# A change to a kernel

A Trainium2 kernel in raw Bass for eight cores. Each change is traced through the code before it is run; then its result is given, and at the end why.

## The inputs

From the reference program:

~~~python
D_MODEL = 1024
BATCH = 8
SEQ = 2048
DEPTH = 1
HEAD_DIM = 64
A_HEADS = 8
A_KV_HEADS = 2
B_HEADS = 8
B_KV_HEADS = 2
A_WIDTH = A_HEADS * HEAD_DIM
A_KV_WIDTH = A_KV_HEADS * HEAD_DIM
B_WIDTH = B_HEADS * HEAD_DIM
B_KV_WIDTH = B_KV_HEADS * HEAD_DIM
WINDOW = 128
BLOCK = 128
GRID_W = 64
ROPE_THETA = 10000.0
QK_EPS = 1e-6
LN_EPS = 1e-5
DN_ALPHA = (2.0 * DEPTH) ** 0.25
DN_BETA = (8.0 * DEPTH) ** -0.25
IN_SPLITS = (A_WIDTH, A_KV_WIDTH, A_KV_WIDTH, A_WIDTH,
             B_WIDTH, B_KV_WIDTH, B_KV_WIDTH, B_WIDTH,
             D_MODEL, D_MODEL)
IN_WIDTH = sum(IN_SPLITS)
IN_OFFSETS = tuple(int(v) for v in np.cumsum(IN_SPLITS)[:-1])
V_COLUMNS = (2, 6)
kernel_name = "hybrid_gated_window_axial_gqa_deepnorm"
def setup_inputs(seed: int = 0) -> dict:
    key = jax.random.key(seed)
    ks = jax.random.split(key, 12)
    x = jax.random.normal(ks[0], (BATCH, SEQ, D_MODEL), jnp.float32)
    col_scale = jnp.concatenate([
        jnp.full((w,), DN_BETA if i in V_COLUMNS else 1.0, jnp.float32)
        for i, w in enumerate(IN_SPLITS)])
    w_in = jax.random.normal(ks[1], (DEPTH, D_MODEL, IN_WIDTH), jnp.float32) * (D_MODEL ** -0.5) * col_scale
    b_gate = 0.02 * jax.random.normal(ks[2], (DEPTH, 2 * D_MODEL), jnp.float32)
    sink_a = 0.5 * jax.random.normal(ks[3], (DEPTH, A_HEADS), jnp.float32)
    qnorm_b = 1.0 + 0.02 * jax.random.normal(ks[4], (DEPTH, HEAD_DIM), jnp.float32)
    knorm_b = 1.0 + 0.02 * jax.random.normal(ks[5], (DEPTH, HEAD_DIM), jnp.float32)
    w_proj_a = jax.random.normal(ks[6], (DEPTH, A_WIDTH, D_MODEL), jnp.float32) * (A_WIDTH ** -0.5) * DN_BETA
    w_proj_b = jax.random.normal(ks[7], (DEPTH, B_WIDTH, D_MODEL), jnp.float32) * (B_WIDTH ** -0.5) * DN_BETA
    w_out = jax.random.normal(ks[8], (DEPTH, D_MODEL, D_MODEL), jnp.float32) * (D_MODEL ** -0.5) * DN_BETA
    ln_g = 1.0 + 0.02 * jax.random.normal(ks[9], (DEPTH, D_MODEL), jnp.float32)
    ln_b = 0.02 * jax.random.normal(ks[10], (DEPTH, D_MODEL), jnp.float32)
    return {"x": x, "w_in": w_in, "b_gate": b_gate, "sink_a": sink_a, "qnorm_b": qnorm_b,
            "knorm_b": knorm_b, "w_proj_a": w_proj_a, "w_proj_b": w_proj_b, "w_out": w_out,
            "ln_g": ln_g, "ln_b": ln_b}
~~~

## The kernel

This version passes the check below.

~~~python
import contextlib
import numpy as np
import concourse.bass as bass
import concourse.mybir as mybir
from concourse.bass_utils import run_bass_kernel_spmd
F32 = mybir.dt.float32
BF16 = mybir.dt.bfloat16
F32R = mybir.dt.float32r
AF = mybir.ActivationFunctionType
ALU = mybir.AluOpType
SEQ = 2048
DM = 1024
QK_EPS = 1e-6
LN_EPS = 1e-5
DN_ALPHA = 2.0 ** 0.25
ENGS = ("pe", "act", "dve", "pool", "sp")
DMA_POOL = {"sp": 12, "pool": 12, "act": 4}
class Op:
    __slots__ = ("idx", "eng", "fn", "dma", "deps", "signal", "cnt", "pos", "dsem", "dval")
    def __init__(self, idx, eng, fn, dma):
        self.idx = idx
        self.eng = eng
        self.fn = fn
        self.dma = dma
        self.deps = ()
        self.signal = False
        self.cnt = 0
        self.pos = 0
        self.dsem = None
        self.dval = 0
class Sched:
    def __init__(self, nc):
        self.nc = nc
        self.ops = []
        self.last_w = {}
        self.rd_eng = {}
        self.rd_dma = {}
    def op(self, eng, fn, reads=(), writes=(), dma=False):
        o = Op(len(self.ops), eng, fn, dma)
        deps = set()
        for r in reads:
            w = self.last_w.get(r)
            if w is not None:
                deps.add(w)
            if r[0] == "PS":
                deps.update(v for q, v in self.rd_eng.get(r, {}).items() if q != eng)
        for k in writes:
            w = self.last_w.get(k)
            if w is not None:
                deps.add(w)
            deps.update(self.rd_eng.get(k, {}).values())
            deps.update(self.rd_dma.get(k, ()))
        o.deps = tuple(sorted(deps))
        for r in reads:
            if dma:
                self.rd_dma.setdefault(r, []).append(o.idx)
            else:
                self.rd_eng.setdefault(r, {})[eng] = o.idx
        for k in writes:
            self.last_w[k] = o.idx
            self.rd_eng[k] = {}
            self.rd_dma[k] = []
        self.ops.append(o)
        return o
    def _need_sync(self, p, o):
        if p.eng == o.eng and not o.dma:
            if p.eng == "pe":
                return False
            if o.pos - p.pos > 8:
                return False
        return True
    def emit(self, es):
        nc = self.nc
        ops = self.ops
        streams = {e: [] for e in ENGS}
        for o in ops:
            o.pos = len(streams[o.eng])
            streams[o.eng].append(o)
        for o in ops:
            for d in o.deps:
                p = ops[d]
                if p.dma:
                    continue
                if self._need_sync(p, o):
                    p.signal = True
        for e in ENGS:
            c = 0
            for o in streams[e]:
                if o.dma:
                    continue
                if o.signal:
                    c += 1
                o.cnt = c
        esem = {e: es.enter_context(nc.semaphore(f"es_{e}")) for e in ("pe", "act", "dve", "pool")}
        dsems = {q: [es.enter_context(nc.semaphore(f"ds_{q}{i}")) for i in range(n)]
                 for q, n in DMA_POOL.items()}
        for q, n in DMA_POOL.items():
            k = 0
            for o in streams[q]:
                if o.dma:
                    o.dsem = (q, k % n)
                    o.dval = 16 * (k // n + 1)
                    k += 1
        def run_stream(e, engobj):
            waited = {}
            def wait(semkey, sem, val):
                if waited.get(semkey, 0) >= val:
                    return
                waited[semkey] = val
                engobj.wait_ge(sem, val)
            for o in streams[e]:
                for d in o.deps:
                    p = ops[d]
                    if p.dma:
                        wait(("d",) + p.dsem, dsems[p.dsem[0]][p.dsem[1]], p.dval)
                    elif self._need_sync(p, o):
                        wait(("e", p.eng), esem[p.eng], p.cnt)
                if o.dma:
                    sem = dsems[o.dsem[0]][o.dsem[1]]
                    if o.dval > 16:
                        wait(("d",) + o.dsem, sem, o.dval - 16)
                    o.fn(engobj).then_inc(sem, 16)
                else:
                    ins = o.fn(engobj)
                    if o.signal:
                        ins.then_inc(esem[e], 1)
            if e in DMA_POOL:
                last = {}
                for o in streams[e]:
                    if o.dma:
                        last[o.dsem] = o.dval
                for k, v in last.items():
                    wait(("d",) + k, dsems[k[0]][k[1]], v)
        block = es.enter_context(nc.Block())
        @block.sync
        def _(eng):
            run_stream("sp", eng)
        @block.tensor
        def _(eng):
            run_stream("pe", eng)
        @block.scalar
        def _(eng):
            run_stream("act", eng)
        @block.vector
        def _(eng):
            run_stream("dve", eng)
        @block.gpsimd
        def _(eng):
            run_stream("pool", eng)
def build_program():
    nc = bass.Bass("TRN2", target_bir_lowering=False)
    d_xT = nc.dram_tensor("xT", [4, 128, 4096], F32, kind="ExternalInput").ap()
    d_x = nc.dram_tensor("x", [SEQ, DM], F32, kind="ExternalInput").ap()
    d_ws = nc.dram_tensor("ws", [128, 8192], F32, kind="ExternalInput").ap()
    d_wg = nc.dram_tensor("wg", [7, 128, 4096], F32, kind="ExternalInput").ap()
    d_wpa = nc.dram_tensor("wpa", [128, 4096], F32, kind="ExternalInput").ap()
    d_wpb = nc.dram_tensor("wpb", [128, 4096], F32, kind="ExternalInput").ap()
    d_wo = nc.dram_tensor("wo", [128, 8192], F32, kind="ExternalInput").ap()
    d_cvec = nc.dram_tensor("cvec", [128, 20], F32, kind="ExternalInput").ap()
    d_gqk = nc.dram_tensor("gqk", [128, 128], F32, kind="ExternalInput").ap()
    d_lng = nc.dram_tensor("lng", [128, DM], F32, kind="ExternalInput").ap()
    d_lnb = nc.dram_tensor("lnb", [128, DM], F32, kind="ExternalInput").ap()
    d_cs = nc.dram_tensor("cs", [128, 1024], F32, kind="ExternalInput").ap()
    d_bias = nc.dram_tensor("biasA", [128, 8 * 384], F32, kind="ExternalInput").ap()
    d_ident = nc.dram_tensor("ident", [128, 128], F32, kind="ExternalInput").ap()
    d_out = nc.dram_tensor("out", [SEQ, DM], F32, kind="ExternalOutput").ap()
    with contextlib.ExitStack() as es:
        def sb(name, shape, dt):
            return es.enter_context(nc.sbuf_tensor(name, shape, dt))
        XT = sb("XT", [128, 4, 8, 512], BF16)
        SZR = sb("SZ", [128, 4096], F32)
        QB = sb("QB", [128, 4, 4, 512], BF16)
        KB = sb("KB", [128, SEQ], BF16)
        VX = sb("VX", [128, 16, 256], BF16)
        ONES = sb("ONES", [128, 32], BF16)
        WROT = sb("WROT", [128, 2, 8, 512], BF16)
        WR = sb("WR", [128, 8192], F32)
        PT = sb("PT", [128, 6, 2, 512], BF16)
        G = sb("G", [128, 5, 512], F32)
        O = sb("O", [128, 2, 512], F32)
        R = sb("R", [128, 2, 512], F32)
        TR = sb("TR", [128, 2, 256], F32)
        D = sb("D", [128, 2, 2, 8], F32)
        QA = sb("QA", [128, 2, 4, 512], BF16)
        KA = sb("KA", [128, SEQ], BF16)
        BIASC = sb("BIASC", [128, 8, 768], BF16)
        T = sb("T", [128, 4096], F32)
        LNG = sb("LNG", [128, DM], F32)
        LNB = sb("LNB", [128, DM], F32)
        CV = sb("CV", [128, 20], F32)
        CVH = sb("CVH", [128, 16], F32)
        ESINK = sb("ESINK", [128, 4], F32)
        IDENT = sb("IDENT", [128, 128], BF16)
        GQK = sb("GQK", [128, 128], F32)
        SS = sb("SS", [128, 2, 10], F32)
        RS = sb("RS", [128, 2, 10], F32)
        STT = sb("STT", [128, 2, 12], F32)
        MV = sb("MV", [128, 2, 2], F32)
        SM = sb("SM", [128, 2, 4], F32)
        NHALF = sb("NHALF", [128, 1], F32)
        SCR = sb("SCR", [128, 12], F32)
        PS = es.enter_context(nc.psum_tensor("PS", [128, 8, 512], F32))
        PSF = PS[:].rearrange("p b f -> p (b f)")
        WS = SZR[:].bitcast(BF16).rearrange("p (k c) -> p k c", k=8)
        SZ = SZR[:].bitcast(BF16).rearrange("p (n c t) -> p n c t", n=2, c=8)
        TAB = T[:, 0:4096].rearrange("p (a t d) -> p a t d", a=4, t=16)
        MT = T[:, 0:2048].bitcast(BF16).rearrange("p (c t) -> p c t", c=8)
        XB = [T[:, 2048 + 1024 * i:3072 + 1024 * i] for i in range(2)]
        QBF = QB[:].rearrange("p n c t -> p n (c t)").bitcast(F32)
        QAF = QA[:].rearrange("p n c t -> p n (c t)").bitcast(F32)
        XB += [QBF[:, i, :] for i in range(3)] + [QAF[:, i, :] for i in range(2)]
        WPA = WR[:, 0:2048].bitcast(BF16).rearrange("p (c o) -> p c o", c=4)
        WPB = WR[:, 2048:4096].bitcast(BF16).rearrange("p (c o) -> p c o", c=4)
        WO = WR[:, 4096:8192].bitcast(BF16).rearrange("p (c o) -> p c o", c=8)
        CS = WR[:, 0:1024].rearrange("p (a t d) -> p a t d", a=2, t=16)
        SQ = [WR[:, 1024 + 640 * i:1664 + 640 * i] for i in range(2)]
        RA = [WR[:, 2304 + 640 * i:2944 + 640 * i] for i in range(2)]
        RB = [WR[:, 3584 + 640 * i:4224 + 640 * i] for i in range(2)]
        RC = [WR[:, 4864 + 640 * i:5504 + 640 * i] for i in range(2)]
        QO = [WR[:, 6144 + 320 * i:6464 + 320 * i].bitcast(BF16) for i in range(2)]
        RG_SZ, RG_W, RG_T = ("RG", "SZ"), ("RG", "W"), ("RG", "T")
        RG_Q0, RG_Q1 = ("RG", "Q0"), ("RG", "Q1")
        RG_B = [("RG", "B", n) for n in range(4)]
        RG_B0, RG_B1, RG_B2 = RG_B[0:3]
        RG_Q = [RG_Q0, RG_Q1]
        s = Sched(nc)
        def pk(b, h=None):
            return [("PS", b, 0), ("PS", b, 1)] if h is None else [("PS", b, h)]
        def mm(out, lhsT, rhs, start, stop, reads, writes, skip=False):
            s.op("pe", lambda e: e.matmul(out, lhsT=lhsT, rhs=rhs, start=start, stop=stop, skip_group_check=skip),
                 reads=reads, writes=writes)
        def act(out, in_, func, reads, writes, bias=None, scale=None):
            kw = {}
            if bias is not None:
                kw["bias"] = bias
            if scale is not None:
                kw["scale"] = scale
            s.op("act", lambda e: e.activation(out=out, in_=in_, func=func, **kw), reads=reads, writes=writes)
        def tt(eng, out, in0, in1, op, reads, writes):
            s.op(eng, lambda e: e.tensor_tensor(out=out, in0=in0, in1=in1, op=op), reads=reads, writes=writes)
        def stt(out, in0, scalar, in1, op0, op1, reads, writes):
            s.op("dve", lambda e: e.scalar_tensor_tensor(out=out, in0=in0, scalar=scalar, in1=in1, op0=op0, op1=op1),
                 reads=reads, writes=writes)
        def dma(eng, out, in_, reads, writes):
            s.op(eng, lambda e: e.dma_start(out=out, in_=in_), reads=reads, writes=writes, dma=True)
        sw_n = [0]
        def switch(rg):
            k = sw_n[0]
            sw_n[0] += 1
            s.op("dve", lambda e: e.memset(SCR[:, k:k + 1], 0.0), writes=[rg])
        def load_ws(kc, after=()):
            dma("pool", WS[:, kc, :], d_ws[:, kc * 1024:(kc + 1) * 1024], [RG_SZ] + list(after), [("WS", kc)])
        def load_xt(n, k0, k1, after=()):
            dma("pool", XT[:, n, k0:k1, :], d_xT[n, :, k0 * 512:k1 * 512].rearrange("p (k t) -> p k t", t=512),
                list(after), [("XT", n, k) for k in range(k0, k1)])
        def wg_piece(g, slot, q):
            dma("pool", WROT[:, slot, 2 * q:2 * q + 2, :],
                d_wg[g, :, q * 1024:(q + 1) * 1024].rearrange("p (k c) -> p k c", c=512), [], [("W", slot, q)])
        bg = []
        def background(fn, tag=None):
            bg.append((tag, fn))
        slow = []
        def flush(tag):
            k = max([i for i, b_ in enumerate(bg) if b_[0] == tag], default=-1)
            for _ in range(k + 1):
                bg.pop(0)[1]()
        def load_wg(i):
            for q in range(4):
                background((lambda q: lambda: wg_piece(seq[i], i % 2, q))(q), ("WG", i))
        dma("sp", CV[:], d_cvec, [], [("CV",)])
        dma("sp", CS, d_cs.rearrange("p (a t d) -> p a t d", a=2, t=16), [RG_W], [("CS",)])
        dma("sp", GQK[:], d_gqk, [], [("GQK",)])
        load_ws(0)
        load_xt(0, 0, 2)
        load_ws(1)
        load_ws(2)
        load_xt(0, 2, 4)
        s.op("pool", lambda e: e.memset(ONES[:], 1.0), writes=[("ONES",)])
        s.op("pool", lambda e: e.memset(NHALF[:], -0.5), writes=[("NHALF",)])
        load_ws(3, [("WS", 0)])
        load_ws(4, [("WS", 0)])
        load_xt(0, 4, 6, [("WS", 1)])
        load_ws(5, [("WS", 2)])
        load_ws(6, [("XT", 0, 2)])
        load_xt(0, 6, 8, [("WS", 3)])
        load_ws(7, [("WS", 4)])
        dma("pool", IDENT[:], d_ident, [], [("IDENT",)])
        load_xt(1, 0, 4, [("WS", 5)])
        load_xt(1, 4, 8, [("WS", 6)])
        act(ESINK[:], CV[:, 16:20], AF.Exp, reads=[("CV",)], writes=[("ESINK",)])
        s.op("dve", lambda e: e.tensor_scalar_mul(out=CVH[:], in0=CV[:, 0:16], scalar1=0.5),
             reads=[("CV",)], writes=[("CVH",)])
        for qk in range(2):
            for hf in range(2):
                g_own = GQK[:, 64 * qk + 32 * hf:64 * qk + 32 * hf + 32].unsqueeze(1).to_broadcast([128, 16, 32])
                tt("dve", TAB[:, qk, :, 32 * hf:32 * hf + 32], CS[:, 0], g_own, ALU.mult,
                   [("GQK",), ("CS",), RG_T, RG_W], [("TAB", qk, hf)])
                stt(TAB[:, 2 + qk, :, 32 * hf:32 * hf + 32], CS[:, 1], 1.0 if hf == 0 else -1.0, g_own,
                    ALU.mult, ALU.mult, [("GQK",), ("CS",), RG_T, RG_W], [("TAB", 2 + qk, hf)])
        KTAB = [("TAB", a, h) for a in range(4) for h in range(2)]
        def s_part(t, kc, bk, part):
            n, tt_ = t // 4, t % 4
            xs = XT[:, n, kc, tt_ * 128:(tt_ + 1) * 128]
            rd = [("XT", n, kc), ("WS", kc), RG_SZ]
            if part == 0:
                mm(PS[:, bk, 0:512], xs, WS[:, kc, 0:512], kc == 0, kc == 7, rd, pk(bk))
            elif part == 1:
                mm(PS[:, bk + 1, 0:384], xs, WS[:, kc, 512:896], kc == 0, kc == 7, rd, pk(bk + 1))
            else:
                mm(PS[:, bk + 1, 384:512], WS[:, kc, 896:1024], xs, kc == 0, kc == 7, rd, pk(bk + 1))
        def s_mm(t, bk):
            for part in (1, 2, 0) if t > 3 else (1, 0):
                for kc in range(8):
                    s_part(t, kc, bk, part)
        def ka_first(kc):
            mm(PS[:, 4, :], WS[:, kc, 896:1024], XT[:, 0, kc, :], kc == 0, kc == 7,
               [("XT", 0, kc), ("WS", kc), RG_SZ], pk(4))
        def s_copy(t, bk):
            act(VX[:, t, :], PS[:, bk + 1, 128:384], AF.Copy, pk(bk + 1), [("V", t)])
            if t > 3:
                act(KA[:, t * 128:(t + 1) * 128], PS[:, bk + 1, 384:512], AF.Copy, pk(bk + 1), [("KA", t)])
        def s_rope(t, bk):
            i = t % 2
            pq = PSF[:, bk * 512:bk * 512 + 640]
            for qk, lo, nh in ((0, 0, 8), (1, 512, 2)):
                for a, dst, kd in ((0, RA[i], "RA"), (2, RB[i], "RB")):
                    tab = TAB[:, a + qk, t, :].unsqueeze(1).to_broadcast([128, nh, 64])
                    tt("dve", dst[:, lo:lo + nh * 64].rearrange("p (h d) -> p h d", d=64),
                       pq[:, lo:lo + nh * 64].rearrange("p (h d) -> p h d", d=64), tab, ALU.mult,
                       pk(bk + qk) + KTAB + [RG_W, RG_T], [(kd, i, qk)])
            act(SQ[i], pq, AF.Square, pk(bk) + pk(bk + 1) + [RG_W], [("SQ", i)], scale=0.125)
            ra = RA[i].rearrange("p (h s d) -> p h s d", s=2, d=32)
            rb = RB[i].rearrange("p (h s d) -> p h s d", s=2, d=32)
            rc = RC[i].rearrange("p (h s d) -> p h s d", s=2, d=32)
            for hf in range(2):
                tt("pool", rc[:, :, hf, :], ra[:, :, hf, :], rb[:, :, 1 - hf, :], ALU.add,
                   [("RA", i, 0), ("RA", i, 1), ("RB", i, 0), ("RB", i, 1), RG_W], [("RC", i, hf)])
        def s_stat(t):
            i = t % 2
            s.op("dve", lambda e: e.tensor_reduce(out=SS[:, i, :], in_=SQ[i].rearrange("p (h d) -> p h d", d=64),
                                                  axis=mybir.AxisListType.X, op=ALU.add),
                 reads=[("SQ", i), RG_W], writes=[("SS", i)])
            act(RS[:, i, :], SS[:, i, :], AF.Ln, [("SS", i)], [("RS", i)], bias=QK_EPS, scale=1.0)
            act(RS[:, i, :], RS[:, i, :], AF.Exp, [("RS", i)], [("RS", i)], scale=-0.5)
        def s_final(t):
            i = t % 2
            tt("dve", QO[i].rearrange("p (h d) -> p h d", d=64), RC[i].rearrange("p (h d) -> p h d", d=64),
               RS[:, i, :].unsqueeze(2).to_broadcast([128, 10, 64]), ALU.mult,
               [("RC", i, 0), ("RC", i, 1), ("RS", i), RG_W], [("QO", i)])
        def s_tr(t, bk):
            i = t % 2
            ptr = PSF[:, bk * 512:bk * 512 + 320].bitcast(BF16)
            for c in range(5):
                o_, i_ = ptr[:, c * 128:(c + 1) * 128], QO[i][:, c * 128:(c + 1) * 128]
                s.op("pe", (lambda o_, i_: lambda e: e.transpose(o_, i_, IDENT[:]))(o_, i_),
                     reads=[("QO", i), ("IDENT",), RG_W], writes=pk(bk))
            act(QB[:, t // 4, :, (t % 4) * 128:(t % 4 + 1) * 128], ptr[:, 0:512].rearrange("p (c t) -> p c t", c=4),
                AF.Copy, pk(bk) + [RG_B[t // 4]], [("QB", t)])
            act(KB[:, t * 128:(t + 1) * 128], ptr[:, 512:640], AF.Copy, pk(bk), [("KB", t)])
        dense_rr = [0]
        banks = [6, 7]
        def dense_bank():
            dense_rr[0] += 1
            return banks[(dense_rr[0] - 1) % len(banks)]
        fill = []
        done = set()
        final_done = set()
        cur = [None]
        def pump(n):
            k = 0
            while k < n:
                if cur[0] is None:
                    if not fill:
                        return k
                    bank = dense_bank()
                    tag, mms, fin = fill.pop(0)
                    if tag[0] == "PJ":
                        while any((4 * tag[1] + c_, tag[3]) not in final_done for c_ in range(4)):
                            tick()
                    cur[0] = [tag, mms, fin, bank, 0]
                tag, mms, fin, bank, i = cur[0]
                mms[i](bank)
                cur[0][4] += 1
                k += 1
                if cur[0][4] == len(mms):
                    cur[0] = None
                    done.add(tag)
                    if fin is not None:
                        fin(bank)
            return k
        def ensure(tags):
            while any(t_ not in done for t_ in tags):
                assert pump(1) == 1, tags
        def wx_mms(wv, wkeys, f0, n, rg):
            def one(kc):
                def go(bank):
                    mm(PS[:, bank, :], wv[:, kc, f0:f0 + 128], XT[:, n, kc, :], kc == 0, kc == 7,
                       [wkeys(kc), ("XT", n, kc)] + rg, pk(bank))
                return go
            return [one(kc) for kc in range(8)]
        def q_wrot(gi, f, n):
            mms = wx_mms(WROT[:, gi % 2], lambda kc: ("W", gi % 2, kc // 2), f * 128, n, [])
            def first(bank):
                flush(("WG", gi))
                first_mm(bank)
            first_mm = mms[0]
            mms[0] = first
            return mms
        def add_qa(slot, c, n, after=None):
            def fin(bank):
                s.op("dve", lambda e: e.tensor_copy(out=QA[:, n % 2, c, :], in_=PS[:, bank, :]),
                     reads=pk(bank) + [RG_Q[n % 2]], writes=[("QA", c, n % 2)])
                if after is not None:
                    after()
            fill.append((("QA", c, n), q_wrot(slot, c, n), fin))
        g_rr = [0]
        def next_g():
            g_rr[0] += 1
            return (g_rr[0] - 1) % 5
        def add_z(slot, m, c, n, after=None):
            ch = 4 * m + c
            def fin(bank):
                gi = next_g()
                act(G[:, gi, :], PS[:, bank, :], AF.Tanh, pk(bank), [("G", gi)], scale=0.5)
                stt(SZ[:, n % 2, ch, :], G[:, gi, :], 1.0, PS[:, bank, :], ALU.add, ALU.mult,
                    pk(bank) + [("G", gi), RG_SZ], [("SZ", ch, n % 2)])
                if after is not None:
                    after()
            fill.append((("Z", ch, n), q_wrot(slot, c, n), fin))
        def add_p3(slot, o, n, after=None):
            gs = {}
            def fin_gate(w):
                def fin(bank):
                    gs[w] = next_g()
                    act(G[:, gs[w], :], PS[:, bank, :], AF.Tanh, pk(bank) + [("CVH",)], [("G", gs[w])],
                        bias=CVH[:, 8 * w + o:8 * w + o + 1], scale=0.5)
                    if w == 1 and after is not None:
                        after()
                return fin
            def fin_proj(w):
                def fin(bank):
                    gi = gs[w]
                    stt(G[:, gi, :], G[:, gi, :], 1.0, PS[:, bank, :], ALU.add, ALU.mult, pk(bank) + [("G", gi)], [("G", gi)])
                    if w == 1:
                        tt("dve", MT[:, o, :], G[:, gs[0], :], G[:, gs[1], :], ALU.add,
                           [("G", gs[0]), ("G", gs[1]), RG_T], [("MT", o)])
                return fin
            def proj_mms(w):
                wv, kw = (WPA, "WPA") if w == 0 else (WPB, "WPB")
                def one(kc):
                    def go(bank):
                        mm(PS[:, bank, :], wv[:, kc, o * 128:(o + 1) * 128], SZ[:, n % 2, 4 * w + kc, :],
                           kc == 0, kc == 3, [(kw, kc), ("SZ", 4 * w + kc, n % 2), RG_W, RG_SZ], pk(bank))
                    return go
                return [one(kc) for kc in range(4)]
            return ([(("GT", w, o, n), q_wrot(slot, 2 * w + o % 2, n), fin_gate(w)) for w in range(2)],
                    [(("PJ", w, o, n), proj_mms(w), fin_proj(w)) for w in range(2)])
        now = [0]
        due = {}
        def later(k, fn):
            due.setdefault(now[0] + k, []).append(fn)
        def tick():
            now[0] += 1
            for fn in due.pop(now[0], []):
                fn()
            if bg:
                bg.pop(0)[1]()
            elif slow:
                slow.pop(0)()
        xb_keys = lambda i: [("XB", i, 0), ("XB", i, 1)]
        def xslot(t):
            return t % 3 if t < 9 else t - 6 if t < 12 else t - 12 if t < 15 else 6
        def xrg(t):
            return {2: RG_B0, 3: RG_B1, 4: RG_B2, 5: RG_Q0, 6: RG_Q1}.get(xslot(t), RG_T)
        x_next = {0: 3, 1: 4, 2: 5, 3: 6, 4: 7, 5: 8, 6: 12, 7: 13, 8: 14}
        def load_x(t):
            i = xslot(t)
            dma("sp", XB[i], d_x[t * 128:(t + 1) * 128, :], [xrg(t)], xb_keys(i))
        def add_wo(t):
            i, st, rg = xslot(t), t % 2, xrg(t)
            xb = XB[i]
            def mms(h):
                def one(kc):
                    def go(bank):
                        mm(PS[:, bank, :], MT[:, kc, (t % 4) * 128:(t % 4 + 1) * 128], WO[:, kc, h * 512:(h + 1) * 512],
                           kc == 0, kc == 7, [("MT", kc), ("WO", kc), RG_W, RG_T], pk(bank))
                    return go
                return [one(kc) for kc in range(8)]
            def fin(h):
                def go(bank):
                    xh = xb[:, h * 512:(h + 1) * 512]
                    stt(xh, xh, 4.0 * DN_ALPHA, PS[:, bank, :], ALU.mult, ALU.add,
                        pk(bank) + [("XB", i, h), rg], [("XB", i, h)])
                    s.op("dve", lambda e: e.bn_stats(out=STT[:, st, 6 * h:6 * h + 6], in_=xh),
                         reads=[("XB", i, h), rg], writes=[("STT", st, h)])
                    if h == 1:
                        stats()
                return go
            def stats():
                s.op("dve", lambda e: e.bn_aggr(out=MV[:, st, :], in_=STT[:, st, :]),
                     reads=[("STT", st, 0), ("STT", st, 1)], writes=[("MV", st)])
                s.op("dve", lambda e: e.tensor_scalar_add(out=SM[:, st, 0:1], in0=MV[:, st, 1:2], scalar1=16.0 * LN_EPS),
                     reads=[("MV", st)], writes=[("SM", st, 0)])
                tt("pool", SM[:, st, 1:2], SM[:, st, 0:1], NHALF[:], ALU.pow, [("SM", st, 0), ("NHALF",)], [("SM", st, 1)])
                if t in (12, 13, 15):
                    s.op("dve", lambda e: e.tensor_scalar(out=SM[:, st, 2:3], in0=MV[:, st, 0:1], scalar1=SM[:, st, 1:2],
                                                          scalar2=-1.0, op0=ALU.mult, op1=ALU.mult),
                         reads=[("MV", st), ("SM", st, 1)], writes=[("SM", st, 2)])
                if t < 12:
                    later(2, norm)
                elif t < 15:
                    later(1, norm)
                else:
                    norm()
            def part(lo, hi):
                ks = [("XB", i, h) for h in range(lo, hi)]
                return slice(512 * lo, 512 * hi), ks
            def gain(lo, hi):
                sl, ks = part(lo, hi)
                stt(xb[:, sl], xb[:, sl], MV[:, st, 0:1], LNG[:, sl], ALU.subtract, ALU.mult,
                    ks + [("MV", st), ("LNG",), rg], ks)
            def back(lo, hi):
                sl, ks = part(lo, hi)
                stt(xb[:, sl], xb[:, sl], SM[:, st, 1:2], LNB[:, sl], ALU.mult, ALU.add,
                    ks + [("SM", st, 1), ("LNB",), rg], ks)
            def scale(lo, hi):
                sl, ks = part(lo, hi)
                act(xb[:, sl], xb[:, sl], AF.Identity, ks + [("SM", st, 1), ("SM", st, 2), rg], ks,
                    bias=SM[:, st, 2:3], scale=SM[:, st, 1:2])
            def affine(eng, tab, key, op, lo, hi):
                sl, ks = part(lo, hi)
                tt(eng, xb[:, sl], xb[:, sl], tab[:, sl], op, ks + [key, rg], ks)
            def send(lo, hi):
                sl, ks = part(lo, hi)
                dma("sp", d_out[t * 128:(t + 1) * 128, sl], xb[:, sl], ks + [rg], [])
            def norm():
                if t in (12, 13):
                    scale(0, 2)
                    affine("pool", LNG, ("LNG",), ALU.mult, 0, 2)
                    later(4, shift)
                elif t < 15:
                    gain(0, 2)
                    later(1, store)
                else:
                    gain(0, 1)
                    scale(1, 2)
                    back(0, 1)
                    send(0, 1)
                    affine("dve", LNG, ("LNG",), ALU.mult, 1, 2)
                    affine("dve", LNB, ("LNB",), ALU.add, 1, 2)
                    send(1, 2)
            def shift():
                affine("dve", LNB, ("LNB",), ALU.add, 0, 2)
                send(0, 2)
            def store():
                back(0, 2)
                send(0, 2)
                if t in x_next:
                    later(6, lambda: load_x(x_next[t]))
            for h in range(2):
                fill.append((("WO", t, h), mms(h), fin(h)))
        biasv = d_bias.rearrange("p (h q) -> p h q", h=8)
        def load_bias():
            for r in range(2):
                dma("pool", BIASC[:, :, r * 384:(r + 1) * 384], biasv, [], [("BIAS", r)])
        def load_wp():
            for w_, d_, k_, n in ((WPA, d_wpa, "WPA", 4), (WPB, d_wpb, "WPB", 4), (WO, d_wo, "WO", 8)):
                for q in range(n):
                    slow.append((lambda w_, d_, k_, q: lambda: dma(
                        "pool", w_[:, q, :], d_[:, q * 1024:(q + 1) * 1024], [RG_W], [(k_, q)]))(w_, d_, k_, q))
        def s_post(p):
            if p < 16:
                s_rope(p, sbk[p])
            if 0 < p:
                s_final(p - 1)
            if p < 16:
                s_stat(p)
        seq = [0, 1, 2] + [0, 3, 4, 5, 6, 1, 2] * 2 + [3, 4, 5, 6] * 2
        seq_n = [0]
        def group():
            i = seq_n[0]
            seq_n[0] += 1
            def after():
                if i + 2 < len(seq):
                    load_wg(i + 2)
            return seq[i], i, after
        def add_qas(ns):
            g, slot, after = group()
            assert g == 0
            for n in ns:
                for c in range(4):
                    add_qa(slot, c, n, after if (n, c) == (ns[-1], 3) else None)
        def add_zs(m, ns):
            g, slot, after = group()
            assert g == 2 - m
            for n in ns:
                for c in range(4):
                    add_z(slot, m, c, n, after if (n, c) == (ns[-1], 3) else None)
        sbk = {t: 2 * ((t + 3) % 4) for t in range(16)}
        for kc in range(8):
            for t in range(3):
                s_part(t, kc, sbk[t], 1)
                s_part(t, kc, sbk[t], 0)
            ka_first(kc)
        s_copy(0, sbk[0])
        act(KA[:, 0:512], PS[:, 4, :], AF.Copy, pk(4), [("KA", t) for t in range(4)])
        s_copy(1, sbk[1])
        s_post(0)
        load_xt(2, 0, 8)
        s_copy(2, sbk[2])
        s_post(1)
        s_mm(3, sbk[3])
        s_copy(3, sbk[3])
        for t in range(4, 16):
            s_tr(t - 4, sbk[t - 4])
            s_mm(t, sbk[t])
            s_post(t - 2)
            s_copy(t, sbk[t])
            if t == 4:
                load_xt(3, 0, 8)
            if t == 7:
                load_wg(0)
                flush(("WG", 0))
            if t == 9:
                load_wg(1)
                flush(("WG", 1))
            if t == 11:
                load_bias()
        switch(RG_SZ)
        g_qa, g_zb = group(), group()
        for n in range(2):
            for c in range(4):
                add_qa(g_qa[1], c, n, g_qa[2] if (n, c) == (1, 3) else None)
            for c in range(4):
                add_z(g_zb[1], 1, c, n, g_zb[2] if (n, c) == (1, 3) else None)
        add_zs(0, [0, 1])
        XBK, YBK = 4, 5
        st_n = [0]
        it_n = [0]
        class Step:
            def __init__(self, it, kind, c, Q, idx, last):
                self.it, self.kind, self.c, self.Q, self.idx, self.last = it, kind, c, Q, idx, last
                k = st_n[0]
                st_n[0] += 1
                self.pair = 2 * (k % 2)
                self.slot = k % 6
                if kind == "B":
                    self.parts = [(idx, 0, 512)]
                else:
                    b = 4 * Q
                    ps = [[(b - 1, 0, 128), (b + 2, 128, 512)], [(b, 0, 256), (b + 3, 256, 512)],
                          [(b + 1, 0, 384), (b + 4, 384, 512)]][idx]
                    self.parts = [p_ for p_ in ps if 0 <= p_[0] < 16]
                self.lo, self.hi = self.parts[0][1], self.parts[-1][2]
            def scores(self):
                Q, c = self.Q, self.c
                for j, a, b in self.parts:
                    for h in range(2):
                        rows = slice(64 * h, 64 * h + 64)
                        js = slice(j * 128, (j + 1) * 128)
                        if self.kind == "B":
                            lh, rh = KB[rows, js], QB[rows, Q, c, a:b]
                            rd = [("KB", j), RG_B[Q]] + [("QB", t) for t in range(4 * Q, 4 * Q + 4)]
                        else:
                            lh, rh = KA[rows, js], QA[rows, Q % 2, c, a:b]
                            rd = [("KA", j), ("QA", c, Q % 2), RG_Q[Q % 2]]
                        mm(PS[:, self.pair + h, a:b], lh, rh, True, True, rd, pk(self.pair + h))
            def exp(self):
                lo, hi, p_ = self.lo, self.hi, self.pair
                pt = PT[:, self.slot, :, lo:hi]
                act(pt, PS[:, p_:p_ + 2, lo:hi], AF.Exp, pk(p_) + pk(p_ + 1), [("PT", self.slot)], scale=0.125)
            def bias(self):
                lo, hi = self.lo, self.hi
                pt = PT[:, self.slot, :, lo:hi]
                if self.kind == "A":
                    b0 = (2 - self.idx) * 128
                    tt("dve", pt, pt, BIASC[:, 2 * self.c:2 * self.c + 2, b0 + lo:b0 + hi], ALU.mult,
                       [("PT", self.slot), ("BIAS", 0), ("BIAS", 1)], [("PT", self.slot)])
            def pv(self):
                vb = 0 if self.kind == "A" else 128
                for n_, (j, a, b) in enumerate(self.parts):
                    for h in range(2):
                        rows = slice(64 * h, 64 * h + 64)
                        if self.kind == "B":
                            sta, sto = self.idx == 0, self.last
                        else:
                            sta, sto = self.idx == 0 and n_ == 0, True
                        mm(PS[rows, XBK, a:b], VX[:, j, vb + 64 * h:vb + 64 * h + 64], PT[:, self.slot, h, a:b], sta, sto,
                           [("V", j), ("PT", self.slot)], pk(XBK, h), skip=True)
            def ones(self):
                for h in range(2):
                    for f in range(2):
                        a, b = max(self.lo, 256 * f), min(self.hi, 256 * f + 256)
                        q = 2 * h + f
                        if a < b:
                            mm(PS[32 * q:32 * q + 32, YBK, a - 256 * f:b - 256 * f], ONES[:], PT[:, self.slot, h, a:b],
                               self.idx == 0, True, [("ONES",), ("PT", self.slot)], pk(YBK, h), skip=True)
        def epilogue(kind, c, Q):
            k = it_n[0] % 2
            it_n[0] += 1
            ch = (0 if kind == "A" else 4) + c
            ensure([("Z", ch, Q)])
            sz, zk = SZ[:, Q % 2, ch, :], ("SZ", ch, Q % 2)
            tt("dve", O[:, k, :], PS[:, XBK, :], sz, ALU.mult, pk(XBK) + [zk, RG_SZ], [("O", k)])
            def turn():
                s.op("dve", lambda e: e.transpose(out=TR[:, k, :], in_=PS[:, YBK, 0:256]), reads=pk(YBK), writes=[("TR", k)])
            def rec():
                d = TR[:, k, 0:256:32]
                if kind == "A":
                    s.op("dve", lambda e: e.tensor_scalar(out=d, in0=d, scalar1=ESINK[:, c:c + 1], scalar2=None, op0=ALU.add),
                         reads=[("TR", k), ("ESINK",)], writes=[("TR", k)])
                s.op("dve", lambda e: e.reciprocal(out=D[:, k, :, :], in_=d.unsqueeze(1).to_broadcast([128, 2, 8])),
                     reads=[("TR", k)], writes=[("D", k, q, f) for q in range(4) for f in range(2)])
                for q in range(4):
                    o, f = q ^ 1, 1 - q % 2
                    s.op("dve", (lambda q, f, o: lambda e: e.tensor_copy(
                        out=D[32 * q:32 * q + 32, k, f, :], in_=D[32 * o:32 * o + 32, k, f, :]))(q, f, o),
                        reads=[("D", k, o, f)], writes=[("D", k, q, f)])
                s.op("dve", lambda e: e.transpose(
                    out=R[:, k, :], in_=D[:, k, :, :].rearrange("p f c -> p (f c)").unsqueeze(2).to_broadcast([128, 16, 32])),
                    reads=[("D", k, q, f) for q in range(4) for f in range(2)], writes=[("R", k)])
            def final():
                tt("dve", sz, O[:, k, :], R[:, k, :], ALU.mult, [("O", k), ("R", k), RG_SZ], [zk])
                final_done.add((ch, Q))
            later(1, rec)
            later(2, final)
            return turn
        def make(its):
            steps = []
            for kind, c, Q in its:
                n = 16 if kind == "B" else 3
                for i in range(n):
                    steps.append(Step(None, kind, c, Q, i, i == n - 1))
            return steps
        def batches(steps):
            out, i = [], 0
            while i < len(steps):
                n = 1 if steps[i].kind == "A" else 2
                out.append(steps[i:i + n])
                i += n
            return out
        windows = [[("B", 0, 0), ("B", 1, 0), ("B", 2, 0), ("A", 0, 0), ("A", 1, 0), ("B", 3, 0), ("A", 2, 0), ("A", 3, 0)]]
        for Q in range(1, 4):
            windows.append([(kd, c, Q) for c in range(4) for kd in ("BA" if Q == 1 else "AB")])
        all_b = [(w, bt) for w, its in enumerate(windows) for bt in batches(make(its))]
        weights = [1.0 for _ in all_b]
        left_b = [sum(x for x, (w, _) in zip(weights, all_b) if w == k) for k in range(4)]
        def start_batch(bt):
            for st in bt:
                if st.kind == "A":
                    ensure([("QA", st.c, st.Q)])
            for st in bt:
                st.scores()
            for st in bt:
                st.exp()
        def p3_all(n, before=()):
            for g in range(4):
                gi, slot, after = group()
                assert gi == 3 + g
                g0, p0 = add_p3(slot, 2 * g, n)
                g1, p1 = add_p3(slot, 2 * g + 1, n, after)
                if g == 0 and before:
                    fill.extend(g0)
                    add_wo(before[0])
                    fill.extend(g1)
                    add_wo(before[1])
                    fill.extend(p0 + p1)
                else:
                    fill.extend(g0 + p0 + g1 + p1)
        def window_fill(w):
            n = w - 1
            switch(RG_B[w - 1])
            if w == 1:
                background(lambda: load_x(2))
            if w == 3:
                switch(RG_Q0)
                for t in range(9, 12):
                    background((lambda t: lambda: load_x(t))(t))
            if w < 3:
                add_qas([w + 1])
            p3_all(n, (4 * n - 2, 4 * n - 1) if n > 0 else ())
            if w < 3:
                k = len(fill)
                add_zs(1, [w + 1])
                add_zs(0, [w + 1])
                z = fill[k:]
                del fill[k:]
                fill.extend(z[0:3])
                add_wo(4 * n)
                fill.extend(z[3:6])
                add_wo(4 * n + 1)
                fill.extend(z[6:8])
            else:
                add_wo(4 * n)
                add_wo(4 * n + 1)
        def ln_loads():
            slow.append(lambda: dma("pool", LNG[:], d_lng, [], [("LNG",)]))
            slow.append(lambda: dma("pool", LNB[:], d_lnb, [], [("LNB",)]))
            for t in range(2):
                slow.append((lambda t: lambda: load_x(t))(t))
        def close_0():
            pump(8)
            whole()
            s_tr(13, dense_bank())
            s_final(14)
            s_stat(15)
        def close_1():
            whole()
            s_tr(14, dense_bank())
            s_final(15)
        def close_2():
            whole()
            s_tr(15, dense_bank())
            switch(RG_W)
            switch(RG_T)
            load_wp()
            ln_loads()
        def whole():
            while cur[0] is not None:
                pump(1)
        closing = [close_0, close_1, close_2]
        s_tr(12, sbk[12])
        s_rope(14, sbk[14])
        dense_rr[0] = 1
        pump(8)
        start_batch(all_b[0][1])
        s_final(13)
        s_stat(14)
        s_rope(15, sbk[15])
        started = 1
        carry = 0.0
        owed = []
        for i, (w, bt) in enumerate(all_b):
            if i < len(closing):
                closing[i]()
            while started < len(all_b) and sum(len(b_) for _, b_ in all_b[i + 1:started]) < 2:
                start_batch(all_b[started][1])
                started += 1
            for st in bt:
                st.pv()
            owed.extend(bt)
            if len(owed) == 4 or bt[-1].last:
                for st in owed:
                    st.ones()
                owed.clear()
            if bt[-1].last:
                turn = epilogue(bt[-1].kind, bt[-1].c, bt[-1].Q)
            for st in all_b[i + 1][1] if i + 1 < len(all_b) else ():
                st.bias()
            if bt[-1].last:
                turn()
            rem = sum(len(f[1]) for f in fill) + (len(cur[0][1]) - cur[0][4] if cur[0] is not None else 0)
            share = rem * weights[i] / left_b[w] + carry
            n_mm = int(share)
            carry = share - n_mm
            pump(n_mm)
            left_b[w] -= weights[i]
            tick()
            if i + 1 < len(all_b) and all_b[i + 1][0] != w:
                while slow:
                    slow.pop(0)()
                window_fill(w + 1)
        switch(RG_Q1)
        load_x(15)
        banks[:] = [6, 7, 0, 1, 2, 3, 4, 5]
        dense_rr[0] %= 2
        p3_all(3, (10, 11))
        for t in range(12, 16):
            add_wo(t)
        while pump(4):
            tick()
        for _ in range(14):
            tick()
        s.emit(es)
    return nc
def _pair_idx(base):
    idx = []
    for c in range(4):
        idx += list(range(base + 64 * c, base + 64 * c + 64))
        idx += list(range(base + 64 * (4 + c), base + 64 * (4 + c) + 64))
    return idx
def _cols(base, n):
    return list(range(base, base + n))
def _pack(w, cols):
    k = w.shape[0] // 128
    m = w[:, np.array(cols, dtype=np.int64)].reshape(k, 128, len(cols)).transpose(1, 0, 2)
    return np.ascontiguousarray(m.reshape(128, k * len(cols)))
def _const_tables():
    p = np.arange(128)
    tb = np.arange(16)
    freqs = 10000.0 ** (-np.arange(16, dtype=np.float64) / 16.0)
    row = 2.0 * tb[None, :] + (p // 64)[:, None]
    col = np.broadcast_to((p % 64)[:, None].astype(np.float64), (128, 16))
    ang = np.concatenate([row[:, :, None] * freqs, col[:, :, None] * freqs], axis=2)
    cs = np.stack([np.cos(ang), np.sin(ang)], axis=1)
    sk = np.arange(128)[:, None]
    qq = np.arange(384)[None, :]
    dist = np.abs(qq - 128 - sk).astype(np.float64)
    bias = np.zeros((128, 8, 384), np.float64)
    for c in range(4):
        for h2 in range(2):
            slope = 2.0 ** (-8.0 * (c + 4 * h2 + 1) / 8.0)
            bias[:, 2 * c + h2, :] = np.where(dist <= 128, np.exp(-slope * dist), 0.0)
    f32 = lambda a: np.ascontiguousarray(a, dtype=np.float32)
    return f32(cs.reshape(128, 1024)), f32(bias.reshape(128, 8 * 384)), f32(np.eye(128))
_CACHE = {}
def kernel(x, w_in, b_gate, sink_a, qnorm_b, knorm_b, w_proj_a, w_proj_b, w_out, ln_g, ln_b):
    x = np.asarray(x, dtype=np.float32)
    w = np.asarray(w_in, dtype=np.float32)[0]
    QA_, KA_, VA_, ZA_, QB_, KB_, VB_, ZB_, GA_, GB_ = 0, 512, 640, 768, 1280, 1792, 1920, 2048, 2560, 3584
    ws = _pack(w, _pair_idx(QB_) + _cols(KB_, 128) + _cols(VA_, 128) + _cols(VB_, 128) + _cols(KA_, 128))
    groups = [_pair_idx(QA_), _pair_idx(ZB_), _pair_idx(ZA_)]
    for g in range(4):
        groups.append(_cols(GA_ + 256 * g, 256) + _cols(GB_ + 256 * g, 256))
    wg = np.stack([_pack(w, g) for g in groups], axis=0)
    rows = np.array(_pair_idx(0), dtype=np.int64)
    every = _cols(0, DM)
    wpa = _pack(np.asarray(w_proj_a, np.float32)[0][rows], every)
    wpb = _pack(np.asarray(w_proj_b, np.float32)[0][rows], every)
    wo = _pack(np.asarray(w_out, np.float32)[0], every)
    cvec = np.zeros((128, 20), np.float32)
    cvec[:, 0:16] = np.asarray(b_gate, np.float32)[0].reshape(16, 128).T
    sk = np.asarray(sink_a, np.float32)[0]
    for c in range(4):
        cvec[:64, 16 + c] = sk[c]
        cvec[64:, 16 + c] = sk[4 + c]
    gqk = np.concatenate([np.asarray(qnorm_b, np.float32)[0], np.asarray(knorm_b, np.float32)[0]])
    gqk = np.ascontiguousarray(np.broadcast_to(gqk[None, :], (128, 128)))
    lng = np.ascontiguousarray(np.broadcast_to(np.asarray(ln_g, np.float32)[0][None, :], (128, DM)))
    lnb = np.ascontiguousarray(np.broadcast_to(np.asarray(ln_b, np.float32)[0][None, :], (128, DM)))
    cs, bias, ident = _const_tables()
    if "nc" not in _CACHE:
        _CACHE["nc"] = build_program()
    nc = _CACHE["nc"]
    shared = {"ws": ws, "wg": wg, "wpa": wpa, "wpb": wpb, "wo": wo, "cvec": cvec, "gqk": gqk, "lng": lng, "lnb": lnb,
              "cs": cs, "biasA": bias, "ident": ident}
    in_maps = []
    for b in range(8):
        m = dict(shared)
        m["xT"] = np.ascontiguousarray(x[b].T.reshape(8, 128, 4, 512).transpose(2, 1, 0, 3).reshape(4, 128, 4096))
        m["x"] = np.ascontiguousarray(x[b])
        in_maps.append(m)
    res = run_bass_kernel_spmd(nc, in_maps, core_ids=list(range(8)))
    return np.stack([np.asarray(r["out"], dtype=np.float32) for r in res.results], axis=0)
~~~

## The check

Each version is built for the chip and then run in the instruction-level simulator with its race detector on. The run must end, and the outputs must be finite and agree with the reference within bounds. A version can fail by a data race, a semaphore race, a deadlock, NaN or inf, wrong values, a read of memory that it has not written, or a refusal by the build. The simulator fills memory that was never written with NaN and refuses most reads of bytes that still belong to an earlier tile. The race detector takes semaphore waits and drains, with what follows from them, as order. Queue order serves between TensorE's matmuls and transposes, except in the row-tile case below; on another engine it does not order a compute instruction's write after an earlier compute instruction's read, whatever the distance. It also counts as data races, when nothing orders them, two engines on one PSUM bank and 32-partition quadrant, reads included; two matmuls from different row tiles of one tiling mode into one bank and quadrant; and two Pool instructions in which different Q7 cores both read or both write the same 16 partitions, the cores being counted from each operand's start partition. A wait on an engine's compute instruction covers its earlier compute instructions. Most reads of SBUF or PSUM bytes last written under another tensor's name are refused, padding included.

## Change 1, to the kernel above

~~~diff
--- before.py
+++ after.py
@@ -376,7 +376,7 @@
                     tag, mms, fin = fill.pop(0)
                     if tag[0] == "PJ":
                         while any((4 * tag[1] + c_, tag[3]) not in final_done for c_ in range(4)):
-                            tick()
+                            tick(True)
                     cur[0] = [tag, mms, fin, bank, 0]
                 tag, mms, fin, bank, i = cur[0]
                 mms[i](bank)
@@ -459,10 +459,14 @@
         due = {}
         def later(k, fn):
             due.setdefault(now[0] + k, []).append(fn)
-        def tick():
+        jobs = []
+        quiet = [False]
+        def tick(force=False):
             now[0] += 1
             for fn in due.pop(now[0], []):
                 fn()
+            if jobs and (force or not quiet[0]):
+                jobs.pop(0)()
             if bg:
                 bg.pop(0)[1]()
             elif slow:
@@ -506,11 +510,11 @@
                     s.op("dve", lambda e: e.tensor_scalar(out=SM[:, st, 2:3], in0=MV[:, st, 0:1], scalar1=SM[:, st, 1:2],
                                                           scalar2=-1.0, op0=ALU.mult, op1=ALU.mult),
                          reads=[("MV", st), ("SM", st, 1)], writes=[("SM", st, 2)])
-                if t < 12:
-                    later(2, norm)
-                elif t < 15:
-                    later(1, norm)
+                if t < 15:
+                    jobs.append(norm)
                 else:
+                    while jobs:
+                        jobs.pop(0)()
                     norm()
             def part(lo, hi):
                 ks = [("XB", i, h) for h in range(lo, hi)]
@@ -540,7 +544,7 @@
                     later(4, shift)
                 elif t < 15:
                     gain(0, 2)
-                    later(1, store)
+                    jobs.append(store)
                 else:
                     gain(0, 1)
                     scale(1, 2)
@@ -637,6 +641,7 @@
         XBK, YBK = 4, 5
         st_n = [0]
         it_n = [0]
+        its_done = [0]
         class Step:
             def __init__(self, it, kind, c, Q, idx, last):
                 self.it, self.kind, self.c, self.Q, self.idx, self.last = it, kind, c, Q, idx, last
@@ -698,6 +703,8 @@
         def epilogue(kind, c, Q):
             k = it_n[0] % 2
             it_n[0] += 1
+            while it_n[0] > 2 and its_done[0] < it_n[0] - 2:
+                jobs.pop(0)()
             ch = (0 if kind == "A" else 4) + c
             ensure([("Z", ch, Q)])
             sz, zk = SZ[:, Q % 2, ch, :], ("SZ", ch, Q % 2)
@@ -716,14 +723,15 @@
                     s.op("dve", (lambda q, f, o: lambda e: e.tensor_copy(
                         out=D[32 * q:32 * q + 32, k, f, :], in_=D[32 * o:32 * o + 32, k, f, :]))(q, f, o),
                         reads=[("D", k, o, f)], writes=[("D", k, q, f)])
+            def final():
                 s.op("dve", lambda e: e.transpose(
                     out=R[:, k, :], in_=D[:, k, :, :].rearrange("p f c -> p (f c)").unsqueeze(2).to_broadcast([128, 16, 32])),
                     reads=[("D", k, q, f) for q in range(4) for f in range(2)], writes=[("R", k)])
-            def final():
                 tt("dve", sz, O[:, k, :], R[:, k, :], ALU.mult, [("O", k), ("R", k), RG_SZ], [zk])
                 final_done.add((ch, Q))
-            later(1, rec)
-            later(2, final)
+                its_done[0] += 1
+            jobs.append(rec)
+            jobs.append(final)
             return turn
         def make(its):
             steps = []
@@ -741,7 +749,8 @@
             return out
         windows = [[("B", 0, 0), ("B", 1, 0), ("B", 2, 0), ("A", 0, 0), ("A", 1, 0), ("B", 3, 0), ("A", 2, 0), ("A", 3, 0)]]
         for Q in range(1, 4):
-            windows.append([(kd, c, Q) for c in range(4) for kd in ("BA" if Q == 1 else "AB")])
+            windows.append([(kd, c, Q) for c in range(4) for kd in "AB"])
+        windows[1] = [("B", 0, 1), ("A", 0, 1), ("B", 1, 1), ("A", 1, 1), ("B", 2, 1), ("A", 2, 1), ("A", 3, 1), ("B", 3, 1)]
         all_b = [(w, bt) for w, its in enumerate(windows) for bt in batches(make(its))]
         weights = [1.0 for _ in all_b]
         left_b = [sum(x for x, (w, _) in zip(weights, all_b) if w == k) for k in range(4)]
@@ -830,6 +839,7 @@
         started = 1
         carry = 0.0
         owed = []
+        biased = set()
         for i, (w, bt) in enumerate(all_b):
             if i < len(closing):
                 closing[i]()
@@ -845,8 +855,11 @@
                 owed.clear()
             if bt[-1].last:
                 turn = epilogue(bt[-1].kind, bt[-1].c, bt[-1].Q)
-            for st in all_b[i + 1][1] if i + 1 < len(all_b) else ():
-                st.bias()
+            for k in (i + 1, i + 2):
+                if k < len(all_b) and k not in biased and (k == i + 1 or not all_b[i + 1][1][-1].last):
+                    biased.add(k)
+                    for st in all_b[k][1]:
+                        st.bias()
             if bt[-1].last:
                 turn()
             rem = sum(len(f[1]) for f in fill) + (len(cur[0][1]) - cur[0][4] if cur[0] is not None else 0)
@@ -855,11 +868,13 @@
             carry = share - n_mm
             pump(n_mm)
             left_b[w] -= weights[i]
+            quiet[0] = i + 2 < len(all_b) and all_b[i + 2][1][0].kind == "A"
             tick()
             if i + 1 < len(all_b) and all_b[i + 1][0] != w:
                 while slow:
                     slow.pop(0)()
                 window_fill(w + 1)
+        quiet[0] = False
         switch(RG_Q1)
         load_x(15)
         banks[:] = [6, 7, 0, 1, 2, 3, 4, 5]
@@ -869,7 +884,7 @@
             add_wo(t)
         while pump(4):
             tick()
-        for _ in range(14):
+        while jobs or due:
             tick()
         s.emit(es)
     return nc
~~~

### Trace

1. The diff, hunk by hunk.
- `pump`: the PJ wait calls `tick(True)`.
- `tick`: new `jobs` queue and `quiet` flag; at most one job per tick.
- `stats`: `norm` becomes a job for t<15 and the queue is drained for t=15; touches MV, SM, XB.
- `norm`: `store` becomes a job; touches SM, XB, `d_out`.
- `its_done` counter; `epilogue` pops jobs until iteration n-2 is final; touches O, TR, D, R slot k.
- The R transpose moves into `final`; `rec` and `final` become jobs.
- `windows[1]` ends A2, A3, B3; windows 2 and 3 are unchanged.
- The bias loop may issue `bias()` for batch i+2; touches PT and BIASC.
- `quiet` is set per batch; the tail loop runs `while jobs or due`.

2. `Sched.op` derives dependencies from emission order. Moving an instruction earlier or later therefore changes which write it sees. The questions are whether each read still follows its writer in emission, and whether any slot is overwritten first.

3. Look-ahead of `start_batch`: it starts batches while the steps in `all_b[i + 1:started]` number fewer than 2. If batch i+1 is B (2 steps), then `started = i+2` and batch i+2 is not started. If batch i+1 is A (1 step), batch i+2 is started as well.

4. The new bias rule issues k=i+2 when `not all_b[i + 1][1][-1].last`. Can it reach an unstarted A step?
- i+1 is B and not last: i+2 is in the same B iteration, and `bias` emits nothing for kind B.
- i+1 is B and last: the condition excludes k=i+2.
- i+1 is A idx 0 or 1: i+2 is A and started by step 3, so its `exp` is already emitted.
- i+1 is A idx 2: last, so excluded.
The `biased` set limits each batch to one multiply. Every bias reads a written PT slot, and at most 6 owed and look-ahead steps are live at once on its 6 slots, which are still handed out in turn.

5. Does `rec` run before `turn` writes TR? `epilogue` appends `rec` at its end, and `turn()` follows in the same trip, before `pump` and `tick`. The `ensure` inside `epilogue` can call `tick(True)`, but it precedes the append. The forced loop in the next epilogue stops once `its_done` reaches `it_n - 2`, by which time the previous `turn` is long emitted. TR is written before it is read.

6. Slot k of O, TR, D and R: the loop emits `final` of iteration n-2 before `O[:, k, :]` is rewritten. Those jobs are in the queue, so `pop(0)` does not fail. The moved transpose reads D keys written in `rec`, which is ahead of it in the FIFO, and the `tt` after it waits through `("R", k)` at distance 1.

7. Quiet pattern. `quiet` at batch i holds when batch i+2 is A. For A,B pairs: quiet on B's last two batches and on A idx 0; free on A idx 1, A idx 2 and six B batches. That gives 8 pops per 11 batches, enough for four softmax jobs plus LN jobs.
For A,A in a row, A idx 1 and idx 2 are quiet too, and the forced loop covers the backlog.

8. SZ reuse. `final` writes `SZ[:, Q % 2, ch]` and PJ waits on `final_done` with forced ticks. Z for w+1 enters the fill after `p3_all(w-1)`, whose PJ entries have already required every final of Q=w-1. Z(w+1) therefore cannot overwrite a slot with a pending final. A forced tick always pops, so the PJ wait ends once the epilogues have been called.

9. Was each epilogue of window n called before a PJ of n is pumped? `window_fill(n+1)` comes after the last batch of window n, whose epilogue is in that trip. `ensure` of QA for the look-ahead pumps only entries already in the fill. The wait terminates.

10. MV and SM slots, `st = t % 2`. `stats` of tile t+2 overwrites `MV[:, st]` and `SM[:, st]`; `gain` of t reads MV and `back` reads `SM[:, st, 1:2]`. Are both emitted first?
- Fill order, w=1: tiles 0, 1 among the Z entries. w=2: tiles 2, 3 at the start after QA (32 matmuls, g0, WO2, g1, WO3), tiles 4, 5 near the end. w=3: tiles 6, 7 first, 8, 9 last. Tail: 10, 11, then 12 to 15.
- The tight pair is the end of one window and the start of the next. Window 3 has no QA: fill is 256 + 128 + 64 = 448 matmuls over 44 batches, about 10 per batch.
- Tile 5 ends 16 matmuls before the end of window 2; tile 4 ends 56 before it, about 4 batches at 14 each. Window 2 ends in B3, whose last two batches are quiet because window 3 opens with A0.

11. Tile 4 against tile 6. Let e be the last batch of window 2. Tile 4 stats fall near e-4. Ticks e-4, e-3 and e-2 are free, and A3's jobs were cleared earlier, so `norm(4)` and `store(4)` pop there. Tile 6 stats need 32 matmuls, near e+3 or e+4. Slot 0 is safe.

12. Tile 5 against tile 7.
- Tile 5 stats fall near e-1, which is quiet. e is quiet and appends rec, final; e+1 is quiet. Queue: norm5, rec, final.
- e+2 pops norm5, leaving rec, final, store5.
- e+3 (A0 last) appends rec', final' and pops rec; norm6 joins near e+3 or e+4.
- e+4 pops final and e+5 pops store5.
Tile 7 stats need 64 matmuls at about 10.2 per batch, so near e+7; Z for Q=3 is done, so `ensure` adds nothing. `store(5)` precedes them by two batches.

13. Tile 9 against tile 11, and x reloads. Window 3 has no quiet end, since `i + 2 < len(all_b)` fails. In the tail one job pops every 4 matmuls and each tile takes 16, so the slots clear. Tile 8 stats fall about two batches before the end, and `store(8)` pops long before tile 10's 32 matmuls finish.
`load_x(x_next[t])` follows `store` by 6 ticks. Tile 3 stores by about e1+9 and x(6) is needed a window later. Tile 5 to 8 and tile 4 to 7 remain: store4 near e-2 gives the load at e+4. Tile 7's first half is read after 56 matmuls, at e+6 (five batches give about 50). The margin is two ticks.
Tile 1 to 4, tile 2 to 5 and tile 0 to 3 have longer gaps; window 2 opens with 32 QA matmuls.

14. Region switches. `switch(RG_B[..])`, `switch(RG_Q0)` and `switch(RG_Q1)` guard QB and QA readers, which are not jobs. At t=15 the drain emits `norm(14)` and `store(14)` after tile 15's stats, and these use the other slot. `shift` stays on `later(4)`, and the final loop ends when `due` empties. DVE pairs more than 8 apart are covered by earlier DVE self-waits, which the new `rec` and `final` chains still supply.

15. No certain fault was found. The riskiest access is tile 7's read of XB slot 1 after `later(6, lambda: load_x(x_next[t]))`, with the SM slot of tile 5 next. Both close by about two batches on estimated pump counts. If either slipped, the result would be wrong values; an uncovered same-engine write is a lesser possibility. The forecast is a pass.

Verdict before the run: it passes the check (chance of passing: 66 in 100).

### Result

The version failed with a data race.

~~~text
RaceCondition: Single-core race (core 0)
READ(QB) without proper synchronization with prior op WRITE(QB) which is DVE instruction #506, but this READ is only synchronized with DVE instructions through #505.
Prior Instruction I-8064 : DVE TensorScalarPtr out=[dt.float32@QB_set:[[4096, 128], [1, 1024]]] in=[dt.float32@QB_set:[[4096, 128], [1, 1024]], dt.float32@MV_set+2:[[4, 128], [1, 1]], dt.float32@LNG_set:[[1024, 128], [1, 1024]]] op0=AluOpType.subtract reverse0=False op1=AluOpType.mult reverse1=False apply_transpose=False is_tensor_scalar_addr=False is_scalar_tensor_tensor=True is_tensor_tensor_scan=False negate_second_output=False 
Current Instruction I-8086 : DVE TensorScalarPtr out=[dt.float32@QB_set:[[4096, 128], [1, 1024]]] in=[dt.float32@QB_set:[[4096, 128], [1, 1024]], dt.float32@SM_set+5:[[8, 128], [1, 1]], dt.float32@LNB_set:[[1024, 128], [1, 1024]]] op0=AluOpType.mult reverse0=False op1=AluOpType.add reverse1=False apply_transpose=False is_tensor_scalar_addr=False is_scalar_tensor_tensor=True is_tensor_tensor_scan=False negate_second_output=False  update:S[es_dve]++1
~~~

## Trying a fix

The message names one DVE pair: `gain` writes the first QB slot with `MV_set+2`, `back` reads it with `SM_set+5`. Slot index 2 and `st` 1 give tile 5. Its write is DVE #506; the read is ordered only through #505. Window 2 holds 352 matmuls over 44 batches, 8 each, so tile 5's statistics come at e-2 and that free tick pops `norm`. `jobs.append(store)` then meets quiet ticks e-1, e, e+1, so `back` comes at e+2. Between stand two Z products, O, the TR transpose, three biases and two switch memsets: nine DVE instructions, none with a self-wait reaching #506. `_need_sync` drops waits beyond distance 8, assuming one. A repair must order every same-engine dependency; dropping that shortcut also covers other job pairs, where moving `store` would mend only one.

~~~diff
--- before.py
+++ after.py
@@ -66,6 +66,4 @@
         if p.eng == o.eng and not o.dma:
             if p.eng == "pe":
-                return False
-            if o.pos - p.pos > 8:
                 return False
         return True
~~~

`back` now waits for the count that `gain` signals, and so does every other DVE, ACT or Pool instruction on an earlier one of its own engine. Such a wait names an instruction earlier in the same stream, so it adds no deadlock, and `waited` skips those already covered. More instructions signal, so the semaphore counts grow. The remaining risk is a wrong-value fault from a late `load_x` or slot reuse; recounted gaps there look wide. Chance of passing: 86 in 100.

The patched version passed the check.

The run confirms the diagnosis and shows no further fault that the patch leaves; the patched version was not run on a chip. It cures the fault and keeps the whole change, giving up the saving of old waits and signals. The count at e-2 to e+2 stays by hand. "A repair must order every same-engine dependency" is too strong: TensorE keeps its exemption, and only dependencies that no wait covers need one. No run tested moving `store` alone.

## Why change 1 failed

The code decides the case: `if o.pos - p.pos > 8: return False` drops a same-engine wait, and the check does not take distance as order. In the passing kernel `later(1, store)` kept `gain` and `back` one tick apart, which protected them.

The wait that `back` does make, on the Pool `pow`, reaches only as far as `tensor_scalar_add`, which comes before `gain`.

The Trainium skill, "VectorE: DVE Perf Modes", measured that one intervening DVE op removes a stale same-engine read. It is laxer than the check, so likely only the checker objects here; chip not run.

The trace in hindsight. Step 14 went wrong: "DVE pairs more than 8 apart are covered by earlier DVE self-waits, which the new `rec` and `final` chains still supply." No pair was counted, and `gain` to `back` was checked only against slot reuse. When `store` heads the queue, `rec` and `final` pop after it and cover nothing. Its remark on t=15 is also off, without harm: tile 15's 16 matmuls span about four ticks, so `norm(14)` and `store(14)` likely pop before tile 15's `stats` and the drain finds the queue empty.

Step 10's counts hid this. `p3_all` has 16×8 + 16×4 = 192 matmuls, so window 3 holds 256 (about 5.8 a batch, not 448 and 10) and window 2 averages 8 a batch, not 14. Tile 4 thus ends about 7 batches before e, not 4 (steps 10, 11). Tile 5's `stats` falls at e-2, not e-1. Step 12's queue "norm5, rec, final" becomes store5, rec, final, with `store` held over three quiet ticks. Tile 6's `stats` comes near e+6, not e+3 or e+4, and tile 7's near e+11, so the margins in steps 11, 12, 13 and 15 were wider than stated. Step 13's tile 3 was put too early: it ends after 96 matmuls, at about e1+12, so it cannot store by e1+9, which is still far ahead of tile 6. Step 15 ranked the risks wrongly: the accesses it called riskiest had room, as the patched version's pass bears out, and it put an uncovered same-engine access, the kind that failed, as "a lesser possibility".

To carry over. Where a scheduler skips same-engine waits beyond a fixed distance, a change that defers work through a queue needs each producer and consumer pair it separates counted out in engine instructions at the longest hold. For a pair beyond that distance, name a wait that the consumer follows and that counts the producer or a later compute instruction of its engine, directly or through another engine, or an explicit drain between the two.
